# A change to a kernel

A Trainium2 kernel in raw Bass. Each change is traced through the code before it is run; then its result is given, and at the end why.

## The inputs

From the reference program:

~~~python
D_MODEL = 1024
BATCH = 1
SEQ = 512
DEPTH = 2
N_MEM = 256
N_MIXERS = 2
N_A = (DEPTH + 1) // 2
N_B = DEPTH // 2
MIX_WIDTH = D_MODEL
MEM_HEADS = 4
MEM_HEAD_DIM = MIX_WIDTH // 4 // MEM_HEADS
MEM_WIDTH = MEM_HEADS * MEM_HEAD_DIM
MIXER_WIDTH = MIX_WIDTH - MEM_WIDTH
GLA_HEADS = 4
GLA_DV = MIXER_WIDTH // GLA_HEADS
GLA_DK = GLA_DV // 2
GLA_HK = GLA_HEADS * GLA_DK
GLA_GATE_RANK = 16
GLA_GATE_TAU = 16.0
GLA_CHUNK = 64
GLA_IN = 2 * GLA_HK + MIXER_WIDTH + GLA_GATE_RANK + MEM_WIDTH + MIX_WIDTH
DIL_GROUPS = ((128, 1), (512, 4), (2048, 16))
DIL_HEADS = 6
DIL_HEAD_DIM = MIXER_WIDTH // DIL_HEADS
DIL_IN = len(DIL_GROUPS) * 3 * MIXER_WIDTH + MEM_WIDTH + MIX_WIDTH
ROPE_THETA = 500000.0
ROPE_DIM = DIL_HEAD_DIM // 4
NORM_EPS = 1e-6
CTX_LEN = 256
GRID_W = 64
HG_WIDTH = D_MODEL // 2
HG_DIM = 128
HG_HEADS = HG_WIDTH // HG_DIM
CHUNK = 64
DA_WIDTH = D_MODEL // 4
DA_HEADS = 4
DA_V = DA_WIDTH // DA_HEADS
DA_QK = DA_V // 2
Q_BLOCK = 128
FT_GROUPS = 4
def setup_inputs(seed=0):
    out = dict(first_inputs(seed))
    for name, value in second_inputs(seed + 1).items():
        if name != "x":
            out[name + "_2"] = value
    return out
def setup_inputs(seed=0):
    import zlib
    import numpy as np
    out = dict(_drawn_inputs(seed))
    spreads = {}
    factors = {'mem_norm_w': 8.0,
     'norm_w': 2.813,
     'b_gate': 2.694,
     'gla_norm_w': 5.505,
     'norm_g_2': 3.02,
     'hg_lb_logits_2': 8.0,
     'hg_onorm_2': 8.0,
     'da_subln_2': 8.0}
    for name, (base, spread) in spreads.items():
        noise = np.random.default_rng([zlib.crc32(name.encode()), seed]).standard_normal(out[name].shape)
        drawn = base * np.exp(spread * noise) if base else spread * noise
        out[name] = __import__('jax').numpy.asarray(drawn.astype(out[name].dtype))
    for name, factor in factors.items():
        out[name] = (out[name] * factor).astype(out[name].dtype)
    return out
~~~

## The kernel

This version passes the check below. Parts that the changes do not touch are left out, as marked.

~~~python
import math
import itertools
from collections import Counter
from contextlib import ExitStack
import numpy as np
import concourse.bass as bass
from concourse import mybir
F32 = mybir.dt.float32
F32R = mybir.dt.float32r
BF16 = mybir.dt.bfloat16
U16 = mybir.dt.uint16
U32 = mybir.dt.uint32
# ... lines 13 to 36 left out
def shape_tables():
# ... lines 38 to 40 left out
        lo, hi = CW[name]
# ... lines 42 to 67 left out
    lv = np.zeros((128, 2, 8, 64))
# ... lines 69 to 97 left out
        self.steps, self.count = [], Counter()
    def add(self, kind, *key):
        self.count[kind] += 1
        self.steps.append((kind, self.count[kind], key))
        return self.count[kind]
class Ring:
    def __init__(self, *aps):
        self.aps, self.until, self.busy, self.i = list(aps), [() for _ in aps], [False] * len(aps), 0
    def full(self):
        return all(self.busy)
    def take(self):
        assert not self.full()
        while self.busy[self.i % len(self.aps)]:
            self.i += 1
        j = self.i % len(self.aps)
        self.i += 1
        self.busy[j] = True
        return j, self.aps[j], self.until[j]
    def done(self, j, *points):
        self.until[j], self.busy[j] = points, False
# ... lines 118 to 132 left out
        need = ACT_SET.get(func)
# ... lines 134 to 151 left out
    for _ in range(start):
        next(follow, None)
    due = 0
    for _ in lead:
# ... lines 156 to 159 left out
    for _ in follow:
# ... lines 161 to 163 left out
    for _ in lead:
# ... lines 165 to 171 left out
        self.slot, self.view, self.ready, self.until, self.loads = slot, view, ready, until, loads
class Proj:
    def __init__(self, out, pairs, need, until, copies, free, beside=None):
        self.beside = beside
        self.out, self.pairs, self.need, self.until, self.copies, self.free = out, pairs, need, until, copies, free
        self.n, self.done = 0, []
class Norm:
    def __init__(self, src, outs, col, g, b, need):
        self.src, self.outs, self.col, self.g, self.b, self.need = src, outs, col, g, b, need
        self.split, self.adds, self.los, self.tmps, self.n = len(outs) == 2, 0, 0, [], 0
        self.banks, self.until, self.hn = (0, 1, 2, 3), (), None
class Head:
    def __init__(self, K, V, nt, q, dirs, v, outs, bufs, pair, turn, out):
        self.K, self.V, self.nt, self.q, self.dirs, self.v, self.outs, self.b = K, V, nt, q, dirs, v, outs, bufs
        self.pair, self.turn, self.out, self.need, self.vneed = pair, turn, out, [], []
        self.state, self.q_ready, self.steps, self.lv, self.am, self.slots = {}, {}, [], {}, {}, {}
        self.cum, self.kt, self.dec, self.begun = {}, {}, {}, False
def build(nc, A, out, dump=None):
    with ExitStack() as ctx:
# ... lines 191 to 195 left out
        PS = ctx.enter_context(nc.psum_tensor("PS", [128, 8, 512], F32))[:, :, :]
# ... lines 197 to 206 left out
        MISC = sb("MISC", 128)
# ... lines 208 to 213 left out
        HNB = sb("HNB", 1024)
# ... lines 215 to 234 left out
        MX = EX[:, 0:2048].rearrange("p (i n) -> p i n", i=2)
        hk = lambda k: HT3[:, k, :]
        xt = lambda i: X3[:, i, :] if i < 4 else XC3[:, i - 4, :]
        NBG, GNW, SUBC, LB = MISC[0:96, 0:4], MISC[:, 4:7], MISC[:, 7:9], MISC[:, 9:11]
        LOW = MISC[:, 16:32].rearrange("p (d l a) -> p d l a", d=2, l=2)
        ONEM = MISC[:, 32:48].rearrange("p (d l a) -> p d l a", d=2, l=2)
# ... lines 241 to 253 left out
        bank = lambda b: PS[:, b, :]
        def banks(*ids):
            return Ring(*[bank(b) for b in ids])
        def pair(b):
            return PS[:, b:b + 2, :]
        P = Plan()
# ... lines 260 to 269 left out
        def fence():
            return P.add("fence")
        def load(src, kt, n, slot=None):
            if slot is None:
                slot = wturn[0] % 2
                wturn[0] += 1
            src = src if isinstance(src, list) else [(0, n, src)]
# ... lines 277 to 282 left out
        def load_flat(ap, cols):
            slot = wturn[0] % 2
            wturn[0] += 1
            wloads[slot] += 16
# ... lines 287 to 304 stand in the diff
            return p
        def eng_of(n):
            return "a" if n % 2 else "d"
        def tok(act_k, i, chunk, c0, n, ring, need, dst, eng, scale=None, free=(), K=8):
            j, bk, until = ring.take()
            p = proj_now(bk[:, 0:n], [(act_k(k)[:, 128 * i:128 * i + 128], chunk.view[:, k, c0:c0 + n]) for k in range(K)],
                         chunk, need, until, [(eng, dst, bk[:, 0:n], scale)], free)
            ring.done(j, *p.done)
            return p
        def feat(act_k, lo, hi, chunk, c0, m, ring, need, dst, eng, scale=None, free=(), K=8):
            j, bk, until = ring.take()
            p = proj_now(bk[0:m, 0:hi - lo], [(chunk.view[:, k, c0:c0 + m], act_k(k)[:, lo:hi]) for k in range(K)],
                         chunk, need, until, [(eng, dst, bk[0:m, 0:hi - lo], scale)], free)
# ... lines 318 to 321 left out
        def norm_begin(v):
            v.n = P.add("norm1", v)
            v.hn = v.hn or hn_bufs
        def norm_end(v):
            assert P.add("norm2", v) == v.n
            if v.b is not None:
# ... lines 328 to 354 left out
        th = norms([Norm(MX[:, i, :], [HT3], 128 * i, vec("mem_norm"), None, [("mem", 16)]) for i in range(2)])
# ... lines 356 to 399 left out
        def gate_job(wcols, ring, need, slots=(None,)):
# ... lines 401 to 415 left out
        def project_out(BRv, nb, tiles, gain, extra, W, copies, finish, need=None, r=None, between=None):
# ... lines 417 to 433 left out
            got = turned(tiles[0])
            for i in tiles:
                points, got = got, turned(i + 1) if i + 1 in tiles else None
                ps, bs = [], []
                for c, w in enumerate(W):
# ... lines 439 to 447 left out
                    bs.append(b)
# ... lines 449 to 455 left out
        def gates_applied(BRv):
            ns = [P.add("ga", BRv[:, i, :], G3[:, i, :]) for i in range(4)]
            return {i: ("ga_d", n) for i, n in enumerate(ns)}
        def modulation(l, half, b, slots, ahead=0, until=(), width=512):
            bk = bank(b)[:, 0:128]
            P.add("mod_0", bk, until)
            count = 6144 // width
            def chunk(c):
                return load(A["w_mod_2"][l][:, width * c:width * c + width], 8, width, slots[c])
            w = chunk(0)
            yield
            for c in range(count):
                n = P.add("mod_m", w, bk, P.count["mod_0"], width)
                wuntil[w.slot] = (("mod_m", n),)
# ... lines 470 to 479 stand in the diff
                    w = chunk(c + 1)
                yield
# ... lines 482 to 488 left out
        PBs, PTs = [ar.get(256) for _ in range(4)], [ar.get(256) for _ in range(4)]
# ... lines 490 to 494 left out
        gbufs = [dict(E=ar.get(512), KT=ar.get(384), SP=ar.get(8 * 192), A=ar.get(256)) for _ in range(2)]
        n = P.count["fence"]
# ... lines 497 to 500 left out
        th = norms([Norm(X3[:, i, :], [HT3], 128 * i, vec("norm"), None, [("x", 16)]) for i in range(4)])
        r = banks(0, 1, 2, 3, 4, 5, 6)
# ... lines 503 to 589 left out
        for _ in with_some(with_some(rounds(lanes), gates, 0.55), mods, 1.2):
            pass
        for _ in itertools.chain(gates, mods):
# ... lines 593 to 596 left out
        tr = banks(0, 1)
        ths = []
        def then_normed(i, ps, bs):
            v = Norm(X3[:, i, :], [HT3], 128 * i, vec("norm", 8), None, [*ps[0].done, *ps[1].done, gated[3]])
            v.banks = (2, 3)
            ths.append(v)
# ... lines 603 to 609 left out
        def rec_bufs(K, V, nt, nd, mask, early, late, products, weights, decays):
            TT = 128 * nt
            def own(get):
                return dict(SP=[Ring(get(nt * V)) for _ in range(nd)], QH=[Ring(get(TT)) for _ in range(nd)], DEC=[Ring(decays.pop()) for _ in range(nd)])
            both = dict(KH=Ring(early(TT)), KT=[Ring(early(K * nt)) for _ in range(nd)], mask_need=mask)
            first = own(early)
            both.update(X=Ring(*[late(7 * 256) for _ in range(3)]), M=Ring(*[late(1024) for _ in range(2)], *products), A=Ring(*weights))
            second = own(late)
            both.update(mask=[late(256) for _ in range(nd)])
            return [dict(both, **first), dict(both, **second)]
# ... lines 620 to 625 stand in the diff
                jq, qh, qh_until = b["QH"][d].take()
                jd, dec, dec_until = b["DEC"][d].take()
                H.kt[d], H.dec[d] = kt, dec
                H.state[d] = dict(sp=sp[0:K, 0:nt * V].rearrange("p (i n) -> p i n", n=V), until=sp_until, at={})
                H.slots[d] = (jt, js, jq, jd)
# ... lines 631 to 642 stand in the diff
                    got.append(("hp_v", m))
                    yield
                b["KH"].done(jk, ("hp_t", m))
                H.state[d]["kt_ready"] = got[-1]
                H.steps += [(a, d) for a in range(nt - 1)]
            H.steps.sort()
# ... lines 649 to 656 stand in the diff
                    order = H.dirs[d][3]
                    m = P.add("hp5", H, a, d, bk[0:K, V * s_:V * s_ + V], n)
                    H.state[d]["at"][order[a + 1]] = ("hp_u", m)
                    H.state[d]["last"] = ("hp_u", m)
                    b["KT"][d].done(H.slots[d][0], ("hp_g", n))
                    b["DEC"][d].done(H.slots[d][3], ("hp_u", m))
                H.turn.done(j, ("hp_u", m))
            if before:
                while not before.begun:
                    yield
                while H.pair.full():
# ... lines 668 to 677 left out
        def levels_begin(H, u):
            i, d = H.units[u]
            j, xb, until = H.b["X"].take()
            n = P.add("hl1", H, i, d, xb, until)
            H.lv[u] = dict(j=j, xb=xb, exped=("hl_e", n))
# ... lines 683 to 689 stand in the diff
            L = H.lv[u]
            L["jS"], L["S"], until = H.pair.take()
            n = P.add("hl3", H, i, d, L, until)
            L["multiplied"] = ("hl_m", n)
            H.b["X"].done(L["j"], ("hl_m", n))
        def levels_reduce(H, u):
            i, d = H.units[u]
            L = H.lv[u]
# ... lines 698 to 700 left out
            H.pair.done(L["jS"], ("hl_z", n))
            H.am.setdefault(i, []).append((jm, M, ja, Am, ("hl_r", n)))
        def output(H, i):
            j, bk, until = H.out.take()
            n = P.add("ho", H, i, bk, until)
            for jm, M, ja, Am, _ in H.am[i]:
                H.b["M"].done(jm, ("ho", n))
                H.b["A"].done(ja, ("ho", n))
            return i, n, j, bk
# ... lines 710 to 716 stand in the diff
                i, d = H.units[u]
                if u + 1 < len(H.units):
                    levels_weigh(H, u + 1)
                if u + 2 < len(H.units):
                    levels_begin(H, u + 2)
                yield
                if u + 1 < len(H.units):
# ... lines 724 to 740 stand in the diff
            return cols, ("cols", n)
        def pieces_of(a, *widths):
# ... lines 743 to 749 left out
        qkT = [ar.get(6 * 512).rearrange("p (f n) -> p f n", f=6) for _ in range(2)]
        VV = [ar.get(4 * 384).rearrange("p (i n) -> p i n", i=4) for _ in range(2)]
        SGs, RTs = [ar.get(384) for _ in range(2)], [ar.get(192) for _ in range(2)]
        SBs, PTbs = [ar.get(1280) for _ in range(2)], [ar.get(1280) for _ in range(2)]
        P.add("ld", "dm", DM, A["k_const"][:, CW["dil"][0]:CW["dil"][1]], P.count["fence"], ())
        normed = [("norm_m", 2 * P.count["norm2"])]
        th = ths[3]
        wb = A["w_in_b"][0]
        dcs = con("drope").rearrange("p (c i n) -> p c i n", c=2, i=4)
        lring, oring = banks(3, 4), banks(7)
        tring = banks(5, 6)
        lring.until[:] = normed, out_until[4]
        tring.until[:] = out_until[5], out_until[6]
        oring.until[0] = out_until[7]
        SG, RT, SB, PTb = Ring(*SGs), Ring(*RTs), Ring(*SBs), Ring(*PTbs)
        sall, sall_until = PS[:, 0:3, :], [(*normed, *tr.until[0], *tr.until[1])]
        qk_done, qk_until = {}, [(), ()]
        def head_project(h):
            QK, V_ = qkT[h % 2], VV[h % 2]
            done, late = [], None
            free = qk_until[h % 2]
# ... lines 771 to 860 left out
        tring.until[1], oring.until[0] = r.until
# ... lines 862 to 950 left out
        for l in range(2):
            both = l == 0
            nt = 6 if both else 4
# ... lines 954 to 996 left out
            th = [*ths[5], *ths[order[-1]]]
# ... lines 998 to 1005 left out
            for who, (n, name, tiles0, off) in enumerate(((T, "k_dft", 0, 0), (TC, "k_dftc", 4, 512))):
# ... lines 1007 to 1019 left out
                for f in range(2):
                    j, bk, until = tring.take()
                    p = proj_now(bk[:, 0:n], [(cs64[:, 128 * c:128 * c + 128], PQ[:, c, f, 0:n]) for c in range(2)], None, ready, until,
# ... lines 1023 to 1025 left out
            fence()
            n, ar.at = P.count["fence"], base
            sets = []
            for b_ in range(2):
# ... lines 1030 to 1034 left out
                sets.append((t6[0], t6[1:3], t6[3:5], t6[5].rearrange("p (i n) -> p i n", i=6), t6[6].rearrange("p (i n) -> p i n", i=6)))
            w1, third = wslots[1], ar.get(768)
            sets.append((w1[:, 0:768], [w1[:, 768 * j:768 * j + 768] for j in (1, 2)], [w1[:, 768 * j:768 * j + 768] for j in (3, 4)],
                         third.rearrange("p (i n) -> p i n", i=6), BR[:, :, 384:512]))
            set_until = [(), (("spill", spilled[0]),), ()]
            early, beside = Arena(at=early_at), Arena(at=ar.at, size=early_at)
            def late(cols):
                return (beside if beside.at + cols <= early_at else early).get(cols)
            hb = rec_bufs(128, 128, 6, 2, ("mask", 32 * (l + 1)), early.get, late, [HNB],
                          [X[:, 3840:3968], X[:, 3968:4096], XC[:, 1664:1792], XC[:, 1792:1920]], [XC[:, 1920 + 8 * j:1928 + 8 * j] for j in range(4)])
            for b_ in hb:
# ... lines 1046 to 1052 stand in the diff
            for h in range(4):
                QF, KF, LG, VH, GH = sets[h % 3]
                H = Head(128, 128, 6, QF, [(KF[0], LG[0], 0, [4, 5, 0, 1, 2, 3]), (KF[1], LG[1], 1, [5, 4, 3, 2, 1, 0])],
                         [VH[:, i, :] for i in range(6)], list(range(nt)), hb[h % 2], hpair, hturn if h else prr, hout)
                H.to = [BR[:, i, 128 * h:128 * h + 128] for i in range(nt)]
                H.gate = [GH[:, i, :] for i in range(nt)]
# ... lines 1059 to 1065 stand in the diff
                ws = [early_w[h]] if h in early_w else []
                def weights(n):
                    while len(ws) <= min(n, 4):
                        ws.append(load(pieces(h)[len(ws)], 8, 128, slots(h)[len(ws)]))
                    return ws[n] if n < 5 else None
                if slots is None:
                    w = load([(128 * j, 128, a) for j, a in enumerate(pieces(h)[:3])], 8, 384)
                    ws += [Chunk(w.slot, w.view[:, :, 128 * j:128 * j + 128], w.ready, w.until, ()) for j in range(3)]
                else:
# ... lines 1075 to 1139 stand in the diff
                due[0] += FILL[l][i < 4]
                while due[0] >= 1:
                    due[0] -= 1
                    next(filling, None)
            attention_stage(l, [4, 5, 0, 1, 2, 3] if both else [0, 1, 2, 3], QKT, DV, BR, PAs, PTds, SQ, fill)
            for _ in filling:
                pass
            fence()
            for d in range(2):
                P.add("ld", "mask", hb[0]["mask"][d].bitcast(U16), A["k_mask"][:, 512 * d:512 * d + 512], P.count["fence"], ())
            levels_first(heads[0])
            split_slot()
            set_until[2] = wuntil[1]
            by_quarter = lambda h: [quarters[(5 * h + j) % 2] for j in range(5)]
            early_w.clear()
            early_w[2] = load(pieces(2)[0], 8, 128, by_quarter(2)[0])
            preps = [prepare(heads[h + 1], heads[h]) for h in range(3)] + [iter(())]
            projects = [project(h, prr=hturn, slots=by_quarter) for h in (2, 3)] + [iter(())] * 2
            mods = modulation(1, XC[:, 1536:1664], 7, ["q2"] * 24, 24, width=256) if both else iter(())
            for h in range(4):
# ... lines 1160 to 1165 stand in the diff
            wuntil[1] = set_until[2]
            W = out_weights(A["w_out_2"][l])
            fence()
            n = P.count["fence"]
            P.add("ld", "spill", X, XSP[:, 0:4096], n, (("spill", spilled[0]),))
            spilled[0] += 16
            if both:
# ... lines 1173 to 1175 left out
            TT = 128 * nt
# ... lines 1177 to 1181 left out
            Yf = AR[:, 0:nt * 1024].rearrange("p (i n) -> p i n", i=nt)
# ... lines 1183 to 1186 left out
            tr = banks(0, 1)
# ... lines 1188 to 1209 left out
            th = norm_end(items[-1])
# ... lines 1211 to 1343 left out
        def pe_program(e):
            mm = lambda o, l, r, start, stop: e.o.matmul(o, l, r, start=start, stop=stop, skip_group_check=True)
            def turn(bk, ins):
# ... lines 1347 to 1353 left out
            def setup(n):
                e.wait_ge("const", CONST_N)
                turn(bank(0), [VR[0:VTOT, :], BR_[0:96, :], GR[0:4, 0:96], GR[0:5, 128:256]]).then_inc(sem("set_pe"))
            def fence(n):
                e.o.drain().then_inc(sem("fence"))
                e.wait_ge("fence", 4 * n)
            def norm2(n, v):
                for hf in range(2):
# ... lines 1362 to 1364 left out
                    e.wait_ge("norm_m", u - len(v.banks))
                    hn = v.hn[n % 2]
                    turn(bank(v.banks[(u - 1) % len(v.banks)]), [hn[:, 128 * (4 * hf + k):128 * (4 * hf + k + 1)] for k in range(4)]).then_inc(sem("norm_t"))
# ... lines 1368 to 1373 left out
            def pj1(n, p):
# ... lines 1375 to 1382 left out
            def ma_t(n, m):
                e.wait_ge("ma_e", n)
                e.wait_all(m.tb_until)
                turn(m.tb, [m.p[:, 128 * j:128 * j + 128] for j in range(2)]).then_inc(sem("ma_t"))
# ... lines 1387 to 1390 left out
            def turn_(n, t):
                e.wait_all(t.need)
                e.wait_all(t.until)
                turn(t.bk, t.ins).then_inc(sem("turn_p"))
            def mod_m(n, w, bk, zero, width):
                e.wait_ge(*w.ready)
                e.wait_ge("mod_0", zero)
                e.wait_ge("mod_d", n - 1)
# ... lines 1399 to 1404 left out
            def mod_t(n, half, t):
                e.wait_ge("mod_h", n)
                e.o.transpose(t, half, ident).then_inc(sem("mod_t"))
            def gl(n, h, bk, until, ready):
# ... lines 1409 to 1412 left out
            def hp3(n, H, d, a, b, kh, kt, bk, until, kt_until, ready):
                e.wait_ge(*ready)
                e.wait_all(until)
                turn(bk, [kh[0:H.K, 128 * i:128 * i + 128] for i in range(a, b)]).then_inc(sem("hp_t"))
            def hp4(n, H, some, bk, until):
                e.wait_all(H.vneed)
# ... lines 1419 to 1424 left out
            def hl3(n, H, i, d, L, until):
                k, rev = H.dirs[d][0], H.dirs[d][2]
                x3 = L["xb"][0:H.K, :].rearrange("p (l n) -> p l n", l=7)
                e.wait_all(L["weighed"])
# ... lines 1429 to 1439 left out
            def ho(n, H, i, bk, until):
# ... lines 1441 to 1458 left out
                m.then_inc(sem("ho"))
            def g3(n, g, bk, until):
                e.wait_ge("g_o", n)
                e.wait_all(until)
                turn(bk, [g.lg[:, 128 * i:128 * i + 128] for i in range(4)]).then_inc(sem("g_t"))
# ... lines 1464 to 1493 left out
            def qturn(n, ins, tb, until, ready, to, eng, free):
                e.wait_ge(*ready)
                e.wait_all(until)
                turn(tb, ins).then_inc(sem("qturn_p"))
# ... lines 1498 to 1503 left out
            def da_t(n, a, x, lo, hi, tb, until, eng):
                e.wait_ge("da_e", x)
                e.wait_all(until)
                turn(tb, [a.p[:, 128 * j:128 * j + 128] for j in range(lo, hi)]).then_inc(sem("da_t"))
# ... lines 1508 to 1529 left out
            def df_o(n, a):
                e.wait_ge("df_c", n)
                group(bank(5)[:, 256:320], [(a.t[:, 128 * j:128 * j + 128], a.v[j]) for j in range(a.nk)]).then_inc(sem("df_o"))
            def up(n, o, c, HH, ubank, spans, need, normed):
                e.wait_all(need)
                for sp_, (lo, hi) in enumerate(spans):
                    e.wait_all(normed[sp_] if len(spans) == 2 else normed[1])
# ... lines 1537 to 1554 left out
            return dict(setup=setup, fence=fence, norm2=norm2, pj0=pj0, pj1=pj1, ma_s=ma_s, ma_t=ma_t, ma_o=ma_o, turn=turn_, mod_m=mod_m, mod_t=mod_t,
                        gl=gl, hp3=hp3, hp4=hp4, hl3=hl3, ho=ho, g3=g3, g4=g4, g5=g5, g6=g6, qturn=qturn, da_s=da_s, da_t=da_t, da_o=da_o, rr=rr, df_s=df_s,
                        df_t=df_t, df_o=df_o, up=up, dn=dn, dump=dumped(e))
        def act_program(e):
            def rstd(st, n, count, name, v):
                e.wait_ge(name, v)
                e.activation(st[:, n:2 * n], st[:, 0:n], ACT.Ln, scale=1.0 / count, bias=eps).then_inc(sem(name))
                e.wait_ge(name, v + 1)
                e.activation(st[:, n:2 * n], st[:, n:2 * n], ACT.Exp, scale=-0.5).then_inc(sem(name))
            def setup(n):
# ... lines 1565 to 1572 left out
            def fence(n):
                e.o.drain().then_inc(sem("fence"))
                e.wait_ge("fence", 4 * n)
            def norm1(n, v):
# ... lines 1577 to 1582 left out
            def norm2(n, v):
                if v.split:
                    for hf in range(2):
                        e.wait_ge("norm_b", v.adds - 1 + hf)
                        e.wait_ge("norm_l", v.los - 2 + hf - 1)
# ... lines 1588 to 1593 stand in the diff
                        e.wait_all(p.free)
                        e.activation(to, bk, ACT.Copy, scale=1.0 if scale is None else scale).then_inc(sem("pj_a"))
            def ma_x(n, m):
# ... lines 1597 to 1600 left out
            def ga(n, b, g):
                e.activation(g, g, ACT.Silu).then_inc(sem("ga_a"))
            def turn_(n, t):
                if t.eng == "a":
                    e.wait_ge("turn_p", n)
                    for j, (to, bk, scale) in enumerate(t.copies):
                        c = e.activation(to, bk, ACT.Copy, scale=1.0 if scale is None else scale)
                    c.then_inc(sem("turn_a"))
            def gl(n, h, bk, until, ready):
# ... lines 1610 to 1617 left out
            def hp1(n, H, d, kh, kh_until, dec, dec_until, qh, qh_until):
# ... lines 1619 to 1625 left out
                e.activation(dec[0:H.K, 0:H.nt], end.rearrange("p i o -> p (i o)"), ACT.Exp).then_inc(sem("hp_d"))
                e.wait_all(qh_until)
                e.activation(qh, lg, ACT.Exp).then_inc(sem("hp_x"))
            def hp3(n, H, d, a, b, kh, kt, bk, until, kt_until, ready):
                K = H.K
# ... lines 1631 to 1640 left out
            def ho(n, H, i, bk, until):
                st = stat(12, 8, n)
                e.wait_ge("ho", n)
                e.wait_ge("hoe", n - 8)
# ... lines 1645 to 1666 left out
            def qturn(n, ins, tb, until, ready, to, eng, free):
                if eng == "a":
                    e.wait_ge("qturn_p", n)
                    e.wait_all(free)
# ... lines 1671 to 1721 left out
            def hg(n, lg, kf, ready, free):
                e.wait_ge(*ready)
                e.wait_all(free)
                e.activation(kf, lg, ACT.Sigmoid, scale=-1.0).then_inc(sem("hg_s"))
                e.activation(lg, lg, ACT.Sigmoid).then_inc(sem("hg_s"))
            def hq(n, q, ready):
                e.wait_ge(*ready)
                e.activation(q, q, ACT.Silu).then_inc(sem("hq"))
            def hl(n, lg, g):
                e.wait_ge("hg_l", g)
                e.activation(lg, lg, ACT.Ln).then_inc(sem("hl"))
            def hv(n, g, ready):
                e.wait_ge(*ready)
                e.activation(g, g, ACT.Silu).then_inc(sem("hv"))
            def cv(n, o, src, ready, until):
# ... lines 1737 to 1744 left out
                    gt_end(n, late, a_until)
            def gt_end(n, late, a_until):
                hi, lo, v, m, _ = late
# ... lines 1748 to 1754 stand in the diff
            tt, ts, stt, copy = e.o.tensor_tensor, e.o.tensor_scalar, e.o.scalar_tensor_tensor, e.o.tensor_copy
            def setup(n):
                e.wait_ge("set_pe", 1)
                bk = bank(0)
# ... lines 1759 to 1792 left out
                tt(LOW[:, :, 0, :], w[1], w[1], ALU.subtract).then_inc(sem("set_d"))
                tt(w[5], w[1], w[2], ALU.add).then_inc(sem("set_d"))
                e.wait_ge("set_d", 23)
                tt(LOW[:, :, 1, :], w[5], w[1], ALU.subtract).then_inc(sem("set_d"))
                e.wait_ge("set_d", 24)
                ts(ONEM, LOW, -1.0, 1.0, ALU.mult, ALU.add).then_inc(sem("set_d"))
            def fence(n):
                e.o.drain().then_inc(sem("fence"))
                e.wait_ge("fence", 4 * n)
            def norm1(n, v):
# ... lines 1803 to 1805 left out
            def norm2(n, v):
                for hf in range(2):
# ... lines 1808 to 1815 left out
                    tt(to, k3(bank(v.banks[(u - 1) % len(v.banks)])), gb, ALU.mult).then_inc(sem("norm_m"))
                    if v.b is not None:
# ... lines 1818 to 1820 left out
                if v.split:
                    for hf in range(2):
                        ks = slice(4 * hf, 4 * hf + 4)
                        hi, lo = (o[:, ks, v.col:v.col + 128] for o in v.outs)
# ... lines 1825 to 1830 stand in the diff
                        e.wait_all(p.free)
                        if scale == "add":
                            c = tt(to, bk, to, ALU.add)
                        elif scale is None:
# ... lines 1835 to 1838 left out
            def ma_x(n, m):
                st = stat(4, 8, n)
                e.wait_ge("ma_s", n)
                e.wait_ge("ma_f", n - 8)
# ... lines 1843 to 1845 left out
            def ma_t(n, m):
# ... lines 1847 to 1849 left out
                e.wait_ge("ma_t", n)
                e.wait_all(m.t_until)
                copy(m.t[:, 0:256], m.tb[:, 0:256]).then_inc(sem("ma_c"))
            def ma_f(n, m):
# ... lines 1854 to 1856 left out
                ts(m.o, m.ob[:, 0:64], st[:, 3:4], None, ALU.mult).then_inc(sem("ma_f"))
            def ga(n, b, g):
                e.wait_ge("ga_a", n)
                tt(b, b, g, ALU.mult).then_inc(sem("ga_d"))
            def turn_(n, t):
# ... lines 1862 to 1866 left out
            def mod_0(n, bk, until):
                e.wait_all(until)
                e.o.memset(bk, 0.0).then_inc(sem("mod_0"))
            def mod_h(n, half, bk):
                e.wait_ge("mod_m", n)
                e.wait_ge("mod_t", n - 1)
                copy(half, bk).then_inc(sem("mod_h"))
            def mod_d(n, l, c, t, width):
# ... lines 1875 to 1879 left out
                if width == 256:
                    tt(o, t4[:, 0:2], bb, ALU.add).then_inc(sem("mod_e"))
                    e.wait_ge("mod_e", c + 1)
                    tt(o, t4[:, 2:4], o, ALU.add).then_inc(sem("mod_d"))
                else:
                    tt(o, t4, bb, ALU.add).then_inc(sem("mod_d"))
            def gl(n, h, bk, until, ready):
# ... lines 1887 to 1893 left out
            def hp1(n, H, d, kh, kh_until, dec, dec_until, qh, qh_until):
                k, lg, rev, order = H.dirs[d]
                K, nt = H.K, H.nt
# ... lines 1897 to 1900 left out
                e.o.tensor_tensor_scan(o_, con("reset")[0:K, 0:128 * nt], o_, 0.0, ALU.mult, ALU.add).then_inc(sem("hp_c"))
                e.wait_ge("hp_c", n)
                e.wait_all(kh_until)
                tt(kh.rearrange("p (i n) -> p i n", n=128), end.broadcast_to([K, nt, 128]), b3, ALU.subtract).then_inc(sem("hp_s"))
# ... lines 1905 to 1918 left out
            def hl1(n, H, i, d, xb, until):
                k, lg, rev, order = H.dirs[d]
                K = H.K
# ... lines 1922 to 1932 left out
            def hl2(n, H, i, d, L):
# ... lines 1934 to 1939 left out
                m.then_inc(sem("hl_q"))
# ... lines 1941 to 1946 left out
                tt(M.rearrange("p (t n) -> p t n", t=2), L["S"], mk, ALU.mult).then_inc(sem("hl_z"))
# ... lines 1948 to 1951 left out
            def hoe(n, H, i, bk, o):
# ... lines 1953 to 1957 left out
                m.then_inc(sem("hoe"))
# ... lines 1959 to 2010 left out
            def qturn(n, ins, tb, until, ready, to, eng, free):
                if eng == "d":
                    e.wait_ge("qturn_p", n)
                    e.wait_all(free)
# ... lines 2015 to 2095 left out
            def df_o(n, a):
                e.wait_ge("df_o", n)
                copy(a.o, bank(5)[:, 256:320]).then_inc(sem("df_y"))
# ... lines 2099 to 2108 left out
            def qzero(n, q, free):
                e.wait_all(free)
                e.o.memset(q, 0.0).then_inc(sem("qzero"))
            def hg2(n, lg, kf, low, onem, g):
                e.wait_ge("hg_s", 2 * g - 1)
                ts(kf, kf, onem, None, ALU.mult).then_inc(sem("hg_k"))
# ... lines 2115 to 2118 left out
            def cv(n, o, src, ready, until):
# ... lines 2120 to 2127 left out
            def gt_end(n, late, a_until):
                hi, lo, v, m, _ = late
                e.wait_ge("gt_h", m)
                tt(lo, v, hi.bitcast(F32), ALU.subtract).then_inc(sem("gt_l"))
            def dn(n, o, ac, tk, bk, need, y, first, before):
                e.wait_ge("dn", n)
                if first:
                    copy(y, bk).then_inc(sem("dn_d"))
# ... lines 2136 to 2142 stand in the diff
        def pool_program(e):
            tt = e.o.tensor_tensor
            def fence(n):
                e.o.drain().then_inc(sem("fence"))
                e.wait_ge("fence", 4 * n)
# ... lines 2148 to 2150 left out
            def hl1(n, H, i, d, xb, until):
                k, lg, rev, order = H.dirs[d]
                K = H.K
# ... lines 2154 to 2164 left out
            def hl2(n, H, i, d, L):
# ... lines 2166 to 2171 left out
                m.then_inc(sem("hl_p"))
# ... lines 2173 to 2179 left out
        def sp_program(e):
            def setup(n):
# ... lines 2182 to 2190 left out
            def ld(n, name, to, src, fences, need):
                e.wait_ge("fence", 4 * fences)
                e.wait_all(need)
                e.o.dma_start(to, src).then_inc(sem(name), 16)
            def dump_(n, to, src, fences):
                e.wait_ge("fence", 4 * fences)
# ... lines 2197 to 2200 left out
            def stored(n):
                e.wait_ge("out", 64)
                e.wait_ge("dump", 16 * P.count["dump"])
# ... lines 2204 to 2229 left out
        for engine, wrap, program in ((nc.tensor, Queue, pe_program), (nc.scalar, ActQueue, act_program),
                                      (nc.vector, Queue, dve_program), (nc.gpsimd, Queue, pool_program), (nc.sync, Queue, sp_program)):
# ... lines 2232 to 2256 left out
~~~

## The check

Each version is built for the chip and then run in the instruction-level simulator with its race detector on. The run must end, and the outputs must be finite and agree with the reference within bounds. A version can fail by a data race, a semaphore race, a deadlock, NaN or inf, wrong values, a read of memory that it has not written, or a refusal by the build. The simulator fills memory that was never written with NaN and refuses most reads of bytes that still belong to an earlier tile.

## Change 1, to the kernel above

~~~diff
--- before.py
+++ after.py
@@ -287,18 +287,25 @@
             c = Chunk(slot, wslots[slot][:, 0:cols], (f"w{slot}", wloads[slot]), wuntil[slot], [(wslots[slot][:, 0:cols], ap)])
             P.add("load", c)
             return c
-        def proj(out_, pairs, chunk, need, until, copies, free=(), beside=None):
+        def proj(out_, pairs, chunk, need, until, copies, free=(), beside=None, hold=False):
             p = Proj(out_, pairs, [chunk.ready, *need] if chunk else list(need), until, copies, list(free), beside)
+            p.hold = hold
             P.add("pj0", p)
             yield p
             P.add("pj1", p)
             p.n = P.count["pj1"]
             if chunk:
                 wuntil[chunk.slot] = (("pj", p.n),)
-            for eng, *_ in copies:
+            if not hold:
+                count_copies(p)
+        def count_copies(p):
+            for eng, *_ in p.copies:
                 count = copies_a if eng == "a" else copies_d
                 count[0] += 1
                 p.done.append(("pj_" + eng, count[0]))
+        def proj_copies(p):
+            P.add("pjc", p)
+            count_copies(p)
         def proj_now(*a, **kw):
             for p in proj(*a, **kw):
                 pass
@@ -470,10 +477,14 @@
                 if ahead <= c < count - 1:
                     w = chunk(c + 1)
                 yield
+                if width == 256:
+                    yield
                 P.add("mod_h", half, bk)
                 yield
                 P.add("mod_t", half, bank(b)[:, 128:256])
                 yield
+                if width == 256:
+                    yield
                 P.add("mod_d", l, c, bank(b)[:, 128:256], width)
                 yield
                 if c < min(ahead, count - 1):
@@ -620,6 +631,8 @@
         def prepare(H, before=None):
             K, V, nt, b = H.K, H.V, H.nt, H.b
             for d, (k, lg, rev, order) in enumerate(H.dirs):
+                if d:
+                    yield
                 jk, kh, kh_until = b["KH"].take()
                 jt, kt, kt_until = b["KT"][d].take()
                 js, sp, sp_until = b["SP"][d].take()
@@ -631,12 +644,15 @@
                 n = P.add("hp1", H, d, kh[0:K, 0:H.nt * 128], kh_until, dec, dec_until, qh[0:K, 0:nt * 128], qh_until)
                 H.cum[d] = ("hp_c", n)
                 yield
+                yield
                 n = P.add("hp2", H, d, kh[0:K, 0:128 * nt], qh[0:K, 0:128 * nt])
                 H.q_ready[d] = (qh, ("hp_p", n))
                 yield
                 got = []
                 for a in range(0, nt, 4):
                     e = min(nt, a + 4)
+                    while H.turn.full():
+                        yield
                     j, bk, until = H.turn.take()
                     m = P.add("hp3", H, d, a, e, kh, kt, bk, until, kt_until, ("hp_m", n))
                     H.turn.done(j, ("hp_v", m))
@@ -649,8 +665,11 @@
             per = 512 // V
             for g0 in range(0, len(H.steps), per):
                 some = H.steps[g0:g0 + per]
+                while H.turn.full():
+                    yield
                 j, bk, until = H.turn.take()
                 n = P.add("hp4", H, some, bk, until)
+                yield
                 yield
                 yield
                 for s_, (a, d) in enumerate(some):
@@ -683,7 +702,7 @@
             H.begun = u + 1 == len(H.units)
         def levels_weigh(H, u):
             i, d = H.units[u]
-            n = P.add("hl2", H, i, d, H.lv[u])
+            n = H.weighed = P.add("hl2", H, i, d, H.lv[u])
             H.lv[u]["weighed"] = [("hl_p", n), ("hl_q", n)]
         def levels_multiply(H, u):
             i, d = H.units[u]
@@ -710,7 +729,12 @@
         def output_end(H, i, n, j, bk):
             m = P.add("hoe", H, i, bk, n)
             H.out.done(j, ("hoe", m))
-        def recur(H):
+        carried = [None]
+        def carried_end():
+            if carried[0]:
+                carried[0]()
+                carried[0] = None
+        def recur(H, ended):
             late = None
             nd = len(H.dirs)
             for u in range(len(H.units)):
@@ -724,17 +748,20 @@
                     levels_multiply(H, u + 1)
                 yield
                 levels_reduce(H, u)
+                carried_end()
                 yield
                 if d == nd - 1:
                     if late:
                         output_end(H, *late)
                     late = output(H, i)
                 yield
-            yield
-            output_end(H, *late)
             for d in range(nd):
                 H.b["SP"][d].done(H.slots[d][1], ("ho", late[1]))
                 H.b["QH"][d].done(H.slots[d][2], ("ho", late[1]))
+            def last():
+                output_end(H, *late)
+                ended()
+            carried[0] = last
         def scale_cols(cols, l, j, gc):
             for who in range(2):
                 n = P.add("cols", cols[who], modcol(l, j, who), gc)
@@ -1046,7 +1073,6 @@
                 for ring in b_["DEC"]:
                     ring.until[0] = set_until[1]
             SQ = AR[:, early.at - 256:early.at]
-            spans = [(0, 512), (512, 768)]
             prr, early_w = banks(6, 7), {}
             hpair, hturn, hout = Ring(pair(0), pair(2)), banks(4, 6) if both else banks(4, 6, 7), banks(5)
             heads = []
@@ -1059,7 +1085,7 @@
                 heads.append(H)
             def pieces(h, w2=w2):
                 return [w2[:, c + 128 * h:c + 128 * h + 128] for c in (1536, 2048, 0, 512, 1024)]
-            def project(h, prep=iter(()), prr=prr, slots=None, both=both, l=l, sets=sets, heads=heads, th=th, set_until=set_until):
+            def project(h, prr=prr, slots=None, both=both, l=l, sets=sets, heads=heads, th=th, set_until=set_until):
                 QF, KF, LG, VH, GH = sets[h % 3]
                 H = heads[h]
                 free = set_until[h % 3]
@@ -1075,65 +1101,77 @@
                     weights(1)
                 if not both:
                     P.add("qzero", QF[:, 512:768], free)
-                qn = 768 if both else 512
-                def one(n, sp1, o, got, last):
-                    lo, hi = sp1
+                qn, owed = 768 if both else 512, []
+                def settle():
+                    if owed:
+                        j, p, got = owed.pop()
+                        proj_copies(p)
+                        prr.done(j, *p.done)
+                        got += p.done
+                def one(n, lo, last, o, got):
+                    if prr.full():
+                        settle()
+                    while prr.full():
+                        yield
                     j, bk, until = prr.take()
+                    bk = bk[:, 0:256]
                     w = weights(n)
-                    for p in proj(bk[:, 0:hi - lo], [(w.view[:, k, :], hk(k)[:, lo:hi]) for k in range(8)], w, th, until,
-                                  [("a", o[:, lo:hi], bk[:, 0:hi - lo], None)], free):
-                        if hi - lo == 512:
-                            yield
-                    prr.done(j, *p.done)
-                    got += p.done
+                    p = proj_now(bk, [(w.view[:, k, :], hk(k)[:, lo:lo + 256]) for k in range(8)], w, th, until,
+                                 [("a", o[:, lo:lo + 256], bk, None)], free, hold=True)
+                    settle()
+                    owed.append((j, p, got))
                     if slots and last:
                         weights(n + 2)
-                    yield
-                zs, qs = [], []
+                zs, qs, vs = [[], []], [], []
+                for n, o, got, m in ((0, LG[0], zs[0], 768), (1, LG[1], zs[1], 768), (2, QF, qs, qn)):
+                    for lo in range(0, m, 256):
+                        yield from one(n, lo, lo + 256 == m, o, got)
+                        yield
+                settle()
+                yield
                 for d in range(2):
-                    for sp1 in spans:
-                        yield from one(d, sp1, LG[d], zs, sp1 is spans[-1])
-                q_spans = spans if both else spans[:1]
-                for sp1 in q_spans:
-                    yield from one(2, sp1, QF, qs, sp1 is q_spans[-1])
-                for d in range(2):
-                    P.add("hg", LG[d], KF[d], zs[2 * d + 1], free)
+                    P.add("hg", LG[d], KF[d], zs[d][-1], free)
                 nq = P.add("hq", QF[:, 0:qn], qs[-1])
-                n = P.count["hg"]
-                yield
-                for d in range(2):
-                    P.add("hg2", LG[d], KF[d], LOW[:, d, l, h:h + 1], ONEM[:, d, l, h:h + 1], n - 1 + d)
+                ng = P.count["hg"]
                 if slots is None:
                     w = load([(128 * j, 128, a) for j, a in enumerate(pieces(h)[3:])], 8, 256)
                     ws += [Chunk(w.slot, w.view[:, :, 128 * j:128 * j + 128], w.ready, w.until, ()) for j in range(2)]
                 yield
-                for d in range(2):
-                    P.add("hl", LG[d], n - 1 + d)
-                H.need += [("hl", P.count["hl"]), ("hg_k", n), ("hq", nq)] + ([] if both else [("qzero", P.count["qzero"])])
                 for i in range(6):
+                    if i == 2:
+                        for d in range(2):
+                            P.add("hg2", LG[d], KF[d], LOW[:, d, l, h:h + 1], ONEM[:, d, l, h:h + 1], ng - 1 + d)
+                    if i == 4:
+                        for d in range(2):
+                            P.add("hl", LG[d], ng - 1 + d)
+                        H.need += [("hl", P.count["hl"]), ("hg_k", ng), ("hq", nq)] + ([] if both else [("qzero", P.count["qzero"])])
+                    if prr.full():
+                        settle()
+                    while prr.full():
+                        yield
                     j, bk, until = prr.take()
                     v, g = weights(3), weights(4)
                     x = lambda w, i=i: [(hk(k)[:, 128 * i:128 * i + 128], w.view[:, k, :]) for k in range(8)]
                     cv, cg = (("a", o[:, i, :], bk[:, 128 * a:128 * a + 128], None) for a, o in enumerate((VH, GH)))
                     if i < nt:
-                        p = proj_now(bk[:, 0:128], x(v) + x(g), v, [g.ready, *th], until, [cv, cg], free, bk[:, 128:256])
+                        p = proj_now(bk[:, 0:128], x(v) + x(g), v, [g.ready, *th], until, [cv, cg], free, bk[:, 128:256], hold=True)
                         wuntil[g.slot] = wuntil[v.slot]
                     else:
-                        p = proj_now(bk[:, 0:128], x(v), v, th, until, [cv], free)
-                    prr.done(j, *p.done)
-                    next(prep, None)
-                    if i % 3 == 2:
-                        next(prep, None)
+                        p = proj_now(bk[:, 0:128], x(v), v, th, until, [cv], free, hold=True)
+                    settle()
+                    owed.append((j, p, vs))
                     yield
+                settle()
                 if slots and h < 3:
                     early_w[h + 1] = load(pieces(h + 1)[0], 8, 128, slots(h + 1)[0])
-                H.vneed += [p.done[-1]]
-                P.add("hv", GH[:, 0:nt, :], p.done[-1])
+                H.vneed += [vs[-1]]
+                yield
+                P.add("hv", GH[:, 0:nt, :], vs[-1])
                 H.gneed = ("hv", P.count["hv"])
-                yield from prep
             def main(h, heads=heads, set_until=set_until):
-                yield from recur(heads[h])
-                set_until[h % 3] = (("hoe", P.count["hoe"]), ("ho", P.count["ho"]), ("hl_p", P.count["hl2"]), ("hl_q", P.count["hl2"]))
+                def ended():
+                    set_until[h % 3] = (("hoe", P.count["hoe"]), ("ho", P.count["ho"]), ("hl_p", heads[h].weighed), ("hl_q", heads[h].weighed))
+                yield from recur(heads[h], ended)
             filling = itertools.chain(project(0), prepare(heads[0]), project(1))
             due = [0]
             def fill(i, filling=filling, due=due, l=l):
@@ -1160,6 +1198,7 @@
                 together(with_some(with_some(main(h), mods, MODS[h]), projects[h], PROJECTS[l][h]), preps[h], RATE[l][h], 1)
                 for _ in projects[h]:
                     pass
+            carried_end()
             for _ in mods:
                 pass
             join_slot()
@@ -1588,6 +1627,9 @@
                         hi = v.outs[0][:, 4 * hf:4 * hf + 4, v.col:v.col + 128]
                         e.activation(hi, k3(v.tmps[hf]), ACT.Copy).then_inc(sem("norm_h"))
             def pj1(n, p):
+                if not p.hold:
+                    pjc(n, p)
+            def pjc(n, p):
                 for eng, to, bk, scale in p.copies:
                     if eng == "a":
                         e.wait_ge("pj", p.n)
@@ -1748,7 +1790,7 @@
                 e.wait_ge("gt_m", m)
                 e.wait_all(a_until)
                 e.activation(hi, v, ACT.Copy).then_inc(sem("gt_h"))
-            return dict(setup=setup, fence=fence, norm1=norm1, norm2=norm2, pj1=pj1, ma_x=ma_x, ga=ga, turn=turn_, gl=gl, hp1=hp1, hp3=hp3,
+            return dict(setup=setup, fence=fence, norm1=norm1, norm2=norm2, pj1=pj1, pjc=pjc, ma_x=ma_x, ga=ga, turn=turn_, gl=gl, hp1=hp1, hp3=hp3,
                         hl1=hl1, ho=ho, g1=g1, g3=g3, g6=g6, qturn=qturn, da_x=da_x, da_t=da_t, fnorm=fnorm, rr=rr, an=an, rs=rs, df_x=df_x, df_t=df_t, df_q=df_q,
                         hg=hg, hq=hq, hl=hl, hv=hv, cv=cv, gt=gt, gt_end=gt_end, dump=dumped(e))
         def dve_program(e):
@@ -1825,6 +1867,9 @@
                         e.wait_ge("norm_h", v.los - 1 + hf)
                         tt(lo, k3(v.tmps[hf]), hi.bitcast(F32), ALU.subtract).then_inc(sem("norm_l"))
             def pj1(n, p):
+                if not p.hold:
+                    pjc(n, p)
+            def pjc(n, p):
                 for eng, to, bk, scale in p.copies:
                     if eng == "d":
                         e.wait_ge("pj", p.n)
@@ -2136,7 +2181,7 @@
                 else:
                     e.wait_ge("dn_d", before)
                     tt(y, y, bk, ALU.add).then_inc(sem("dn_d"))
-            return dict(setup=setup, fence=fence, norm1=norm1, norm2=norm2, pj1=pj1, ma_x=ma_x, ma_t=ma_t, ma_f=ma_f, ga=ga, turn=turn_, mod_0=mod_0, mod_h=mod_h, mod_d=mod_d,
+            return dict(setup=setup, fence=fence, norm1=norm1, norm2=norm2, pj1=pj1, pjc=pjc, ma_x=ma_x, ma_t=ma_t, ma_f=ma_f, ga=ga, turn=turn_, mod_0=mod_0, mod_h=mod_h, mod_d=mod_d,
                         gl=gl, hp1=hp1, hp2=hp2, hp5=hp5, hl1=hl1, hl2=hl2, hl4=hl4, hoe=hoe, gz=gz, g1=g1, g2=g2, g4=g4, g5=g5, g7=g7, rope_d=rope_d, rope_a=rope_a, qturn=qturn,
                         da_x=da_x, da_t=da_t, da_o=da_o, fnorm=fnorm, rr_c=rr_c, rg=rg, rr=rr, cols=cols, an=an, rs=rs, df_x=df_x, df_w=df_w, df_o=df_o, df_q=df_q,
                         df_f=df_f, qzero=qzero, hg2=hg2, cv=cv, gt=gt, gt_end=gt_end, dn=dn, dump=dumped(e))
~~~

### Trace

1. Hunks in order.
- `proj` gains `hold`; `count_copies` and `proj_copies` (step kind `pjc`) are split off. This touches semaphores `pj_a`/`pj_d` and the Python counters.
- `modulation`: two more yields at width 256 (bank 7).
- `prepare`: more yields, and `while H.turn.full()` before both takes (hturn or prr banks).
- `levels_weigh` records `H.weighed`.
- `recur`: the last `output_end` and the `ended` callback move into `carried` (bank 5, set_until).
- `spans` is removed.
- `project`: 256-column pieces with copies delayed by one (`owed`, `settle`); hg2/hl move into the value loop; `prep` is dropped.
- `main`: set_until is set by `ended`. One `carried_end()` follows the head loop.
- ACT and DVE gain `pjc`.

2. Do the semaphore numbers of held copies agree with the increments? `proj_copies` does `P.add("pjc", p)` and then `count_copies(p)` with no yield between. An unheld projection does the same straight after `pj1`. The ACT handler skips `pj1` if `p.hold` and runs the same body at `pjc`. Counter order is therefore plan order, which is ACT program order. The body waits `e.wait_ge("pj", p.n)`, and `p.n` is set at planning. Kinds absent from an engine's dict already exist (pool lacks most of them), so PE without `pjc` is consistent with that. This closes.

3. Is `p.done` read while empty? In `one`, `prr.done(j, *p.done)` stands only in `settle`, after `proj_copies`. `zs[d][-1]` and `qs[-1]` are read after the closing `settle()`, and `vs[-1]` after the second one. The bank stays busy in the Ring until settled, so no other take can hand it out without its release point.

4. First trips, both=True, prr = banks 6, 7.
- Piece 0 takes bank 6, and nothing is owed. Piece 1 takes bank 7, plans its matmuls, then settles piece 0: pjc, bank 6 released with `pj_a` k.
- Piece 2 takes bank 6 with until `pj_a` k, whose pjc was planned before it.
- Middle trip: piece 3 is LG[1] with lo=0, after `lo + 256 == 768` ended LG[0] at lo=512.
- Last: piece 8 is QF 512:768. For both=False QF stops at 512 and `qzero` fills 512:768.

Every wait points at an earlier plan step, so these queues form no cycle. Each output is 256 fp32, 1 KiB, inside one bank.

5. Could building spin forever on `full()`? Worst case: hturn = banks 4, 6 shared by project and prepare. Project holds at most one bank across a yield, because `settle()` follows each new take. Prepare holds one across the hp4 yields. When both are held, project first settles its own and then takes it. When prepare wants a bank it holds none, so at most one is busy. Draining `projects[h]` alone also advances. This closes without a hang.

6. Weight quarters. `weights(n + 2)` is called after the last piece of n. By then `wuntil[chunk.slot]` already names that piece's `pj`, because `proj` sets it after `pj1` whether held or not. n=0 loads piece 2, n=1 loads 3, n=2 loads 4, in the alternating quarters. The copies read PSUM, not the weights, so the delay is harmless. `early_w[3]` goes to quarter (15)%2 = 1, the quarter of the v weights (13%2 = 1), whose wuntil is the last projection. This closes.

7. Gates. `hg` waits `zs[d][-1]`, the last copy of LG[d]; pj_a grows in ACT order, so all three pieces are covered. At i=2 `hg2` gets `ng - 1 + d` and waits `hg_s >= 2*g-1`. At i=4 `hl` waits `hg_l` of the same index. `ng` is captured after both hg steps, and only one project runs at a time. `H.need` is filled before the project ends, and the project of head h+1 finishes a round before `prepare(heads[h + 1])`. For l=1, `vs[-1]` at i=5 has only a value copy, but it comes after every gate copy on ACT, so `hv` is covered.

8. `hout` is one bank: `banks(5)`. Can `H.out.take()` meet a busy ring? The last output of head 0 keeps bank 5 until `carried_end()`, which the next head reaches in u=0 after `levels_reduce`. Its first `output` is at u=1 (d == 1). Bank 5 is free by then. After head 3 the explicit `carried_end()` runs before `join_slot` and the fence. This closes.

9. Which counts does `ended` see? It runs at u=0 of the next head, before that head's first `output`, so `P.count["ho"]` and `P.count["hoe"]` are still the finished head's. `hl2` has by then been added for the next head, and `heads[h].weighed` replaces the count with the head's own last number. Set 2's `GH` is `BR[:, :, 384:512]`, and head 3 writes its result there. Head 2's last hoe is planned in u=0 and head 3's first hoe only at u=3, both on VectorE; head 3's first `ho` waits for head 2's last `hoe` through the one bank of `hout`, and head 3's first hoe comes behind that `ho`.

10. Does project(3) read `free = set_until[0]` too early? It runs beside main(1), and set_until[0] is now filled only in main(1)'s third advance. Before that it is `()`. The `PROJECTS` rates and the scheduling lines of `with_some` are left out; a rate below one half starts project(3) no earlier than the third lead step. Suppose it starts earlier.
- For LG, KF, QF and VH: the new copy waits `pj` of a PE product planned after head 0's last `hl3` and `ho`. The skill says matmuls complete in program order, and `hl3` waits `weighed`, so the hl2 work behind them is over. These are ordered anyway.
- GH, if read by the last `hoe` on VectorE, is not covered by PE order alone. Its copies come about nine pieces later, after ACT has met later VectorE work through the level steps, whose lines are left out. No failure follows from the printed lines.

11. `prepare`: KH has one buffer, released by `done(jk, ("hp_t", m))` before the added `if d: yield`. KT is released at hp5, and the preparations are in sequence. The SP and QH releases still stand at the end of `recur`, naming `late[1]`, so head 2's preparation finds them.

12. `modulation`: the yields only move steps. `mod_h` follows `mod_m`, `mod_d` follows `mod_t`, and `mods` is drained before `join_slot`. Bank 7 is outside hturn when both is true.

13. `spans`: the printed use in `project` is gone. Later lines that might use the name are left out.

14. Weighing: the riskiest access is project(3)'s write into set 0 while head 0's last output is carried. The PE order behind `e.wait_ge("pj", p.n)` closes most of it, and the start rate decides the rest. Numbering, bank holds and the plan order of waits all close. The forecast is a pass, with a modest chance of a race at that place.

Verdict before the run: it passes the check (chance of passing: 75 in 100).

### Result

The version passed the check.

## Why change 1 passed

A near version failed with a data race:

~~~text
PsumBankConflict: PSUM bank conflict (core 0): Activation READ(PS) and the earlier PE WRITE(PS) both use PSUM bank 6, partitions 0-31, and nothing orders them: the earlier instruction is PE instruction #2784 and engine Activation is only synchronized with PE instructions through #2776.
Prior Instruction I-3529 :  PE Matmult out=[dt.float32@PS_set+3328:[[4096, 128], [1, 256]]] in=[dt.float32@HT_57_set+5632:[[6144, 128], [1, 256]], dt.float32@WR_58_set+6784:[[8192, 128], [1, 128]]] start_tensor_calc=False stop_tensor_calc=True tile_size=(128, 128) tile_position=(0, 0)  update:S[s_pj]++1
[cut]
~~~

From that version to this one (the hunks that bear on the fault; 12 others are left out):

~~~diff
--- before.py
+++ after.py
@@ -1056,12 +1074,11 @@
                     ring.until[0] = set_until[1]
             SQ = AR[:, early.at - 256:early.at]
-            spans = [(0, 512), (512, 768)]
-            prr, early_w = Ring(bank(6)[:, 0:256], bank(6)[:, 256:512]), {}
-            hpair, hturn, hout = Ring(pair(0), pair(2)), banks(4) if both else banks(4, 7), banks(5)
+            prr, early_w = banks(6, 7), {}
+            hpair, hturn, hout = Ring(pair(0), pair(2)), banks(4, 6) if both else banks(4, 6, 7), banks(5)
             heads = []
             for h in range(4):
                 QF, KF, LG, VH, GH = sets[h % 3]
                 H = Head(128, 128, 6, QF, [(KF[0], LG[0], 0, [4, 5, 0, 1, 2, 3]), (KF[1], LG[1], 1, [5, 4, 3, 2, 1, 0])],
-                         [VH[:, i, :] for i in range(6)], list(range(nt)), hb[h % 2], hpair, hturn if h else banks(7), hout)
+                         [VH[:, i, :] for i in range(6)], list(range(nt)), hb[h % 2], hpair, hturn if h else prr, hout)
                 H.to = [BR[:, i, 128 * h:128 * h + 128] for i in range(nt)]
                 H.gate = [GH[:, i, :] for i in range(nt)]
@@ -1093,5 +1110,10 @@
                         got += p.done
                 def one(n, lo, last, o, got):
+                    if prr.full():
+                        settle()
+                    while prr.full():
+                        yield
                     j, bk, until = prr.take()
+                    bk = bk[:, 0:256]
                     w = weights(n)
                     p = proj_now(bk, [(w.view[:, k, :], hk(k)[:, lo:lo + 256]) for k in range(8)], w, th, until,
@@ -1166,5 +1193,5 @@
             early_w[2] = load(pieces(2)[0], 8, 128, by_quarter(2)[0])
             preps = [prepare(heads[h + 1], heads[h]) for h in range(3)] + [iter(())]
-            projects = [project(h, slots=by_quarter) for h in (2, 3)] + [iter(())] * 2
+            projects = [project(h, prr=hturn, slots=by_quarter) for h in (2, 3)] + [iter(())] * 2
             mods = modulation(1, XC[:, 1536:1664], 7, ["q2"] * 24, 24, width=256) if both else iter(())
             for h in range(4):
~~~

The easiest place to break was the delayed copy. Unless the ring is full, `one` plans the next piece's matmuls and only then calls `settle()`, so ScalarE copies one piece while TensorE may write the next. This version keeps the two in different banks: `prr, early_w = banks(6, 7), {}`, later `prr=hturn` over banks 4 and 6 (and 7 when not `both`). `bk = bk[:, 0:256]` uses half of each, and the ring keeps an unsettled bank busy.

The near version had `Ring(bank(6)[:, 0:256], bank(6)[:, 256:512])`: two entries, one bank. Its message fits exactly. The matmul's offset 3328 is 6*512 + 256, the second half of bank 6. Activation is ordered through PE #2776 while the write is #2784, eight instructions later, which is one piece of `for k in range(8)`. The copy's `e.wait_ge("pj", p.n)` covers its own piece and the PE instructions before it, not the next piece. The copy's own read address is cut; likely it is the first half.

The deciding rule is in the message and in the Trainium skill's PSUM page: two engines on one bank and quadrant must be ordered even at disjoint columns. The page says the chip raises an error and reads can return wrong data; no chip run is shown.

The trace in hindsight. The forecast was right. Step 4 decided it, with step 3: pieces alternate banks 6 and 7, and a bank stays busy until settled. Neither step said that the alternation itself keeps the late copy off the bank being written; step 14 ranked project(3)'s write into set 0 higher.

Recounted: nine 256-column pieces for `both`; quarters 15%2 and 13%2 are both 1; `carried_end()` falls in main's third advance.

Steps 8 and 9 rest on the order of `H.units`, steps 10 and 14 on `PROJECTS` and `with_some`, all left out. The pass settles step 13's doubt about `spans` on the paths built, and step 10's for the plan as built, whose instructions this run executed.

To carry over. When a PSUM copy is delayed past the next matmul group, check that the ring's entries lie in different banks, not merely in disjoint columns of one bank.
